# A change to a kernel

A Trainium2 kernel in raw Bass. Each change is traced through the code before it is run; then its result is given, and at the end why.

## The inputs

From the reference program:

~~~python
D_MODEL = 2048
BATCH = 1
SEQ = 512
DEPTH = 1
GRID_W = 64
ROPE_THETA = 10000.0
RMS_EPS = 1e-6
Q_BLOCK = 128
N_HEADS_A = 8
N_KV_A = 2
HEAD_DIM_A = 128
GROUPS_A = N_HEADS_A // N_KV_A
N_HEADS_B = 8
Q_LORA = 512
KV_LORA = 512
NOPE_DIM_B = 128
ROPE_DIM_B = 64
V_DIM_B = 128
QK_DIM_B = NOPE_DIM_B + ROPE_DIM_B
D_FF = ((8 * D_MODEL // 3 + 255) // 256) * 256
PLE_DIM = 256
COL_SIZES = (
    N_HEADS_A * HEAD_DIM_A,
    N_KV_A * HEAD_DIM_A,
    N_KV_A * HEAD_DIM_A,
    Q_LORA,
    KV_LORA,
    ROPE_DIM_B,
    D_MODEL,
    D_MODEL,
)
IN_COLS = sum(COL_SIZES)
SPLITS = tuple(int(s) for s in np.cumsum(COL_SIZES)[:-1])
kernel_name = "hybrid_gqa_mla_gated_encoder_block"
_drawn_inputs = setup_inputs
def setup_inputs(seed: int = 0) -> dict:
    key = jax.random.key(seed)
    ks = jax.random.split(key, 32)
    f32 = jnp.float32
    def w(k, shape, fan_in):
        return jax.random.normal(k, shape, f32) * (fan_in ** -0.5)
    def gain(k, n):
        return 1.0 + 0.02 * jax.random.normal(k, (DEPTH, n), f32)
    return {
        "x": jax.random.normal(ks[0], (BATCH, SEQ, D_MODEL), f32),
        "p": jax.random.normal(ks[1], (DEPTH, BATCH, SEQ, PLE_DIM), f32),
        "g_mix": gain(ks[2], D_MODEL),
        "w_in": w(ks[3], (DEPTH, D_MODEL, IN_COLS), D_MODEL),
        "q_norm_a": gain(ks[4], HEAD_DIM_A),
        "k_norm_a": gain(ks[5], HEAD_DIM_A),
        "q_a_norm": gain(ks[6], Q_LORA),
        "w_q_b": w(ks[7], (DEPTH, Q_LORA, N_HEADS_B * QK_DIM_B), Q_LORA),
        "kv_a_norm": gain(ks[8], KV_LORA),
        "w_kv_b": w(ks[9], (DEPTH, KV_LORA, N_HEADS_B * (NOPE_DIM_B + V_DIM_B)), KV_LORA),
        "w_a_out": w(ks[10], (DEPTH, N_HEADS_A * HEAD_DIM_A, D_MODEL), N_HEADS_A * HEAD_DIM_A),
        "w_b_out": w(ks[11], (DEPTH, N_HEADS_B * V_DIM_B, D_MODEL), N_HEADS_B * V_DIM_B),
        "w_o": w(ks[12], (DEPTH, D_MODEL, D_MODEL), D_MODEL),
        "g_ffn": gain(ks[13], D_MODEL),
        "w_gate_up": w(ks[14], (DEPTH, D_MODEL, 2 * D_FF), D_MODEL),
        "w_down": w(ks[15], (DEPTH, D_FF, D_MODEL), D_FF),
        "g_ple": gain(ks[16], D_MODEL),
        "w_ple_gate": w(ks[17], (DEPTH, D_MODEL, D_MODEL), D_MODEL),
        "w_ple_proj": w(ks[18], (DEPTH, PLE_DIM, D_MODEL), PLE_DIM),
        "g_ple_post": gain(ks[19], D_MODEL),
        "g_final": 1.0 + 0.02 * jax.random.normal(ks[20], (D_MODEL,), f32),
    }
def setup_inputs(seed=0):
    import zlib
    import numpy as np
    out = dict(_drawn_inputs(seed))
    spreads = {}
    factors = {'g_mix': 8.0,
     'q_norm_a': 8.0,
     'k_norm_a': 8.0,
     'q_a_norm': 8.0,
     'kv_a_norm': 8.0,
     'g_ffn': 4.1,
     'g_ple': 64.0,
     'g_ple_post': 55.248,
     'g_final': 8.263}
    for name, (base, spread) in spreads.items():
        noise = np.random.default_rng([zlib.crc32(name.encode()), seed]).standard_normal(out[name].shape)
        drawn = base * np.exp(spread * noise) if base else spread * noise
        out[name] = __import__('jax').numpy.asarray(drawn.astype(out[name].dtype))
    for name, factor in factors.items():
        out[name] = (out[name] * factor).astype(out[name].dtype)
    return out
~~~

## The kernel

This version passes the check below. Parts that the changes do not touch are left out, as marked.

~~~python
from contextlib import ExitStack
import numpy as np
import concourse.bass as bass
from concourse import mybir
F32 = mybir.dt.float32
F32R = mybir.dt.float32r
ALU = mybir.AluOpType
ACT = mybir.ActivationFunctionType
AX_X = mybir.AxisListType.X
P = 128
SEQ = 512
D = 2048
KD = D // P
HEADS, KV_HEADS, HD = 8, 2, 128
GROUP = HEADS // KV_HEADS
LORA = 512
KL = LORA // P
ROPE_B = 64
QK_B = 128 + ROPE_B
D_FF = 5632
CHUNKS = D_FF // 512
PLE = 256
EPS = 1e-6
GRID_W = 64
THETA = 10000.0
COLS = 256
KP = 4
RAW = 4
HL = 2
C_Q, C_K, C_V = 0, 1024, 1280
C_CQ, C_CKV, C_KR = 1536, 2048, 2560
C_GA, C_GB = 2688, 4736
N_QKV, N_GATE = 0, 28
N_LAT = N_GATE + 8 * 7
N_LAST_GATES = N_LAT + 16
N_FIRST_B = N_LAST_GATES + 6
N_B = N_FIRST_B + 2
N_MERGE = N_B + 16
N_WO = N_MERGE + 32
N_FF = N_WO + 32
N_FF_LOOP = N_FF + 4
N_FF_LAST = N_FF_LOOP + 24 * (CHUNKS - 1)
N_E = N_FF_LAST + 12
N_D = N_E + 4
N_PLE = N_D + 8
N_END = N_PLE + 32
G_GATE = 7
G_LAT = G_GATE + 14
G_FIRST_B = G_LAT + 5
G_B = G_FIRST_B + 1
G_MERGE = G_B + 16
G_WO = G_MERGE + 16
G_FF = G_WO + 8
G_FF_LOOP = G_FF + 1
G_FF_LAST = G_FF_LOOP + 12 * (CHUNKS - 1)
G_E = G_FF_LAST + 3
G_D = G_E + 8
G_PLE = G_D + 8
G_END = G_PLE + 8
G_MIX, G_FFN, G_PLEN, G_POST, G_FIN, G_QA, G_KVA, G_QN, G_KN = 0, 16, 32, 48, 64, 80, 84, 88, 89
GAINS = 90
OP_Q, OP_KR, OP_B = 4, 12, 13
OPS_B = 4
def build(nc, xT, pT, gains, tables, mats, w_in, w_qb, w_kvb, w_a, w_b, w_o, w_gu, w_dn, w_pg, w_pp, outT):
    with ExitStack() as ctx:
        def sb(name, shape, dt=F32):
            return ctx.enter_context(nc.sbuf_tensor(name, shape, dt))
        def sem(name):
            return ctx.enter_context(nc.semaphore(name))
# ... lines 70 to 72 left out
        res = sb("res", [P, KD, SEQ])
        tmp = sb("tmp", [P, 4, SEQ])
# ... lines 75 to 83 left out
        r0 = sb("r0", [P, 8, 2, SEQ], F32R)
        r1 = sb("r1", [P, 8, 2, SEQ], F32R)
        r3 = sb("r3", [P, 8, 2, SEQ], F32R)
        with nc.sbuf_tensor("r2", [P, 8, 2, SEQ], F32R) as r2:
            pass
        emb = sb("emb", [P, KD, SEQ])
        ident, ones = (cm[:, i, :] for i in range(2))
        ps = ctx.enter_context(nc.psum_tensor("ps", [P, 8, SEQ], F32))
        gates = nc.dram_tensor("gates", [2, KD, P, SEQ], F32, kind="Internal").ap()
        raw_in = [sem(f"raw_in{i}") for i in range(RAW)]
        w_hi_done, w_lo_done, piece_used = sem("w_hi_done"), sem("w_lo_done"), sem("piece_used")
        emptied = sem("emptied")
        x_in = [sem(f"x_in{i}") for i in range(4)]
        x_first = sem("x_first")
        x_again = [sem(f"x_again{i}") for i in range(2)]
        gains_in, mats_in, tables_in, p_in = sem("gains_in"), sem("mats_in"), sem("tables_in"), sem("p_in")
        gate_in = [sem(f"gate_in{i}") for i in range(2)]
        gate_out = [sem(f"gate_out{i}") for i in range(2)]
        u_hi, u_lo = sem("u_hi"), sem("u_lo")
        sq_done, acc_done, tot_done = sem("sq_done"), sem("acc_done"), sem("tot_done")
        log_done, root_done, refine, rstd_done = sem("log_done"), sem("root_done"), sem("refine"), sem("rstd_done")
        hsq, htot, hlog, hroot = sem("hsq"), sem("htot"), sem("hlog"), sem("hroot")
# ... lines 106 to 111 left out
        p_turned, pt_hi, pt_lo, pv_done = sem("p_turned"), sem("pt_hi"), sem("pt_lo"), sem("pv_done")
        o_hi, o_lo = sem("o_hi"), sem("o_lo")
        gate_sig = sem("gate_sig")
        mrg_sum, mrg_hi, mrg_lo = sem("mrg_sum"), sem("mrg_hi"), sem("mrg_lo")
# ... lines 116 to 130 left out
        def ff_pair(g):
            return (g - G_FF + 2) % 4
        def n_tile(k):
            return (r3 if k < 8 else r0)[:, k % 8]
        K_A, V_A, Q_A = [r2[:, 0], r2[:, 1]], [r2[:, 2], r2[:, 3]], r2[:, 4]
        PT_A = [r2[:, 5], r2[:, 6], r2[:, 7]]
        Q_B, PE_B, K_B, V_B, KR_B = (r1[:, i] for i in range(5))
        PT_B = [r1[:, 5], r1[:, 6], r1[:, 7]]
        PT_BANK = [4, 5, 7, 4]
        PT_BANK_B = [4, 5, 7, 3]
        PT_BANK_LAST = [4, 5, 7, 0]
        FIRST_K_BANK, FIRST_Q_BANK, FIRST_V_BANK = 2, 4, 6
        LOWER, UPPER = slice(0, ROPE_B), slice(ROPE_B, P)
        P_T = [r1[:, 4], r1[:, 5]]
        PROB = 8
        GATE_IN = [12, 8]
        LAST = N_PLE + 28
        LAST_HI, LAST_LO = r1[:, 0:4], r1[:, 4:8]
        TAIL_PAIR = [2 * ff_pair(G_PLE + 7), 2 * ff_pair(G_PLE + 8)]
        TAIL_SUM = [2 * ff_pair(G_PLE + 9), 2 * ff_pair(G_PLE + 10)]
        HALF = [slice(0, 256), slice(256, 512)]
# ... lines 152 to 155 left out
        def _(sp):
            def load(n, j, w, k0, col, cols=COLS):
                src = w[k0 * P:(k0 + KP) * P, :].rearrange("(k p) c -> p k c", p=P)[:, :, bass.ds(col, cols)]
                if not isinstance(n, int) or n >= RAW:
                    sp.wait_ge(w_lo_done, n - RAW + 1)
                sp.dma_start(raw[:, j, :, 0:cols], src).then_inc(raw_in[j], 16)
# ... lines 162 to 191 left out
            load(N_FIRST_B + 1, 3, w_qb, 0, 0)
            for j in range(2):
                load(N_B + j, j, w_in, 4 * j, C_GB + 7 * COLS)
            load(N_B + 2, 2, w_qb, 0, COLS, cols=P)
            load(N_B + 3, 3, w_kvb, 0, COLS)
            with sp.Fori(1, HEADS // 2) as i:
                for s in range(2):
                    cq, ckv = sp.snap(i * (2 * QK_B) + s * COLS), sp.snap(i * (2 * COLS) + s * COLS)
                    load(i * 4 + N_B + 2 * s, 2 * s, w_qb, 0, cq, cols=P if s else COLS)
                    load(i * 4 + N_B + 2 * s + 1, 2 * s + 1, w_kvb, 0, ckv)
            x_tiles = xT.rearrange("(k p) s -> p k s", p=P)
            with sp.Fori(0, 4) as i:
                for s in range(2):
                    col = sp.snap(i * (2 * COLS) + s * COLS)
                    t = sp.snap(i * 4 + 2 * s)
                    for b, w in enumerate((w_a, w_b)):
                        for j in range(2):
                            load(i * 8 + N_MERGE + 4 * s + 2 * b + j, 2 * b + j, w, 4 * j, col)
                    sp.wait_ge(gate_out[0], 16 * HEADS)
                    sp.wait_ge(gate_out[1], 16 * HEADS)
                    if s == 1:
                        sp.wait_ge(p_turned, 8 * HEADS)
                    sp.wait_ge(emptied, i * 4 + 2 * s + G_MERGE - 2)
                    for b in range(2):
                        sp.dma_start(res[:, GATE_IN[s] + 2 * b:GATE_IN[s] + 2 * b + 2, :],
                                     gates[b].rearrange("k p s -> p k s")[:, bass.ds(t, 2), :]
                                     ).then_inc(gate_in[s], 16)
            sp.wait_ge(op_lo, OP_B + OPS_B * HEADS)
            sp.dma_start(res[:, 0:8, :], x_tiles[:, 0:8, :]).then_inc(x_again[0], 16)
            for j in range(4):
                load(N_WO + j, j, w_o, 4 * j, 0)
            sp.wait_ge(emptied, G_WO)
            sp.dma_start(res[:, 8:16, :], x_tiles[:, 8:16, :]).then_inc(x_again[1], 16)
            with sp.Fori(1, 8) as g:
                col = sp.snap(g * COLS)
                for j in range(4):
                    load(g * 4 + N_WO + j, j, w_o, 4 * j, col)
            def group4(n, w, col):
                for j in range(4):
                    load(n + j, j, w, 4 * j, col)
# ... lines 232 to 264 left out
        def _(pe):
# ... lines 266 to 270 left out
            def piece(n, j, bank, xs, first, last, tiles=2, before=None):
                pe.wait_ge(w_lo_done, n + 1)
                s = j % HL
                for k, x in enumerate(xs):
                    if before:
                        before(k)
                    for t in range(tiles):
                        i = product(ps[:, bank + t, :], w_hi[:, s, k, P * t:P * t + P], w_lo[:, s, k, P * t:P * t + P],
                                    x, first and k == 0, last and k == len(xs) - 1)
                i.then_inc(piece_used, 1)
            def free(g, lag=2):
                if not isinstance(g, int) or g >= lag:
                    pe.wait_ge(emptied, g - lag + 1)
# ... lines 284 to 314 left out
            def turn_p(n, kt, banks):
                if kt == 0:
                    pe.wait_ge(p_done, n * 4 + 4)
                if kt == 3 and banks[3] == banks[0]:
                    pe.wait_ge(pt_lo, n * 4 + 1)
                for q in range(4):
                    i = nc.tensor.transpose(ps[:, banks[kt], q * P:(q + 1) * P],
                                            res[:, PROB + q, kt * P:(kt + 1) * P], ident)
                i.then_inc(p_turned, 1)
            def weigh(n, kt, v, pt):
                pe.wait_ge(pt_lo, n * 4 + kt + 1)
                product(ps[:, 6, :], v[:, 0, kt * P:(kt + 1) * P], v[:, 1, kt * P:(kt + 1) * P], pt[kt % 3],
                        kt == 0, kt == 3).then_inc(pv_done, 1)
# ... lines 328 to 380 left out
            gqa_head(HEADS - 1, 1, False)
            def u_group(n, j0, group, step=None):
                free(group)
                for j in range(4):
                    piece(n + j, j0 + j, 2 * (group % 2), u_pieces(j), j == 0, j == 3)
                    if step and j == 1:
                        step()
            u_group(N_LAT + 8, 0, G_LAT + 2, lambda: total(1, 6))
            u_group(N_LAT + 12, 0, G_LAT + 3)
            u_group(N_LAST_GATES, 0, G_LAT + 4, lambda: total(2, 7))
            def mla_q(h, odd):
                free(h * 2 + G_B)
                piece(h * 2 + N_B, 0, 2, [r2[:, k] for k in range(4)], True, True, tiles=1 if odd else 2)
            def mla_kv(h):
                free(h * 2 + G_B + 1)
                piece(h * 2 + N_B + 1, 1, 0, [r2[:, 4 + k] for k in range(4)], True, True)
            pe.wait_ge(u_lo, 24)
            pe.wait_ge(emptied, G_LAT + 4)
            for j in range(2):
# ... lines 400 to 414 left out
            def mla_head(pair, odd):
# ... lines 416 to 419 left out
                pe.wait_ge(op_lo, h * OPS_B + OP_B + OPS_B)
                mla_kv(h + 1)
                for kt in range(3):
                    turn_p(n, kt, PT_BANK_B)
                pe.wait_ge(emptied, h * 2 + G_B + 3)
                turn_p(n, 3, PT_BANK_B)
                weigh(n, 0, V_B, PT_B)
                weigh(n, 1, V_B, PT_B)
                pe.wait_ge(v_copied, h + 2)
                pe.wait_ge(emptied, h * 2 + G_B + 4)
                turn_v(res[:, 3, :], 0)
                weigh(n, 2, V_B, PT_B)
                weigh(n, 3, V_B, PT_B)
            mla_head(0, 0)
            mla_head(0, 1)
            with pe.Fori(1, HEADS // 2 - 1) as pair:
                mla_head(pair, 0)
                mla_head(pair, 1)
            mla_head(HEADS // 2 - 1, 0)
            def merge_group(pair, b, outputs_ready=None):
                free(pair * 2 + G_MERGE + b)
                r = (r3, r0)[b]
                for j in range(2):
                    if outputs_ready:
                        outputs_ready(j)
                    piece(pair * 4 + N_MERGE + 2 * b + j, j, 2 * (1 - b), [r[:, 4 * j + k] for k in range(4)],
                          j == 0, j == 1)
            mla_score(HEADS - 1, 0)
            pe.wait_ge(o_lo, HEADS)
            merge_group(0, 0)
            pe.wait_ge(op_lo, OP_B + OPS_B * HEADS)
            for kt in range(4):
                turn_p(15, kt, PT_BANK_LAST)
            for kt in range(4):
                weigh(15, kt, V_B, PT_B)
            def outputs_ready(j):
                pe.wait_ge(o_lo, HEADS + 4 * j + 4)
            merge_group(0, 1, outputs_ready)
            merge_group(1, 0)
            merge_group(1, 1)
            merge_group(2, 0)
            with pe.Fori(1, 3) as i:
                for s in range(2):
                    merge_group(i * 2 + s, 1)
                    merge_group(i * 2 + s + 1, 0)
            merge_group(6, 1)
            merge_group(7, 0)
            merge_group(7, 1)
            with pe.Fori(0, 4) as i:
                for s in range(2):
                    free(i * 2 + G_WO + s)
                    for j in range(4):
                        pe.wait_ge(mrg_lo, 2 * j + 2)
                        piece(i * 8 + N_WO + 4 * s + j, j, 2 * (1 - s), [m_tile(4 * j + k) for k in range(4)],
                              j == 0, j == 3)
# ... lines 475 to 556 left out
        def _(act):
            def copy(out, in_, scale=1.0):
                return nc.scalar.activation(out, in_, ACT.Copy, scale=scale)
            def whi(n, j):
                count = (n - j) * 4 + 16
                act.wait_ge(raw_in[j], count)
                if isinstance(n, int) and n >= LAST:
                    act.wait_ge(piece_used, N_D + 8)
                    copy(as_4_by_256(LAST_HI[:, j]), raw[:, j]).then_inc(w_hi_done, 1)
                    return
                if not isinstance(n, int) or n >= HL:
                    act.wait_ge(piece_used, n - HL + 1)
                copy(w_hi[:, j % HL], raw[:, j]).then_inc(w_hi_done, 1)
# ... lines 570 to 593 left out
            def op_split(out, in_, scale=1.0):
                copy(out[:, 0, :], in_, scale).then_inc(op_hi, 1)
            SA, SB = float(HD) ** -0.5, float(QK_B) ** -0.5
# ... lines 597 to 603 left out
            def pt_split(n, kt, pt, banks=PT_BANK):
                act.wait_ge(p_turned, n * 4 + kt + 1)
                if kt == 3:
                    act.wait_ge(pv_done, n * 4 + 1)
                elif kt == 0 and not (isinstance(n, int) and n == 0):
                    act.wait_ge(pv_done, n * 4)
                copy(pt[kt % 3][:, 0, :], ps[:, banks[kt], :]).then_inc(pt_hi, 1)
            def o_split(n, out):
                act.wait_ge(pv_done, n * 4 + 4)
                copy(out, ps[:, 6:7, :]).then_inc(o_hi, 1)
            def ln_exp_table():
                nc.scalar.preload_act_table_set("natural_log_exp_and_others")
# ... lines 616 to 735 left out
            def exps_scaled(n):
                def scaled(q):
                    act.wait_ge(rsum_done, n * 4 + q + 1)
                    copy(res[:, PROB + q, :], res[:, PROB + q, :], rrow[:, q:q + 1]).then_inc(p_done, 1)
                for q in range(4):
                    act.wait_ge(max_done, n * 4 + q + 1)
                    if q == 0:
                        act.wait_ge(p_turned, n * 4)
                    nc.scalar.activation(res[:, PROB + q, :], ps[:, 4 + q, :], ACT.Exp, bias=negmax[:, q:q + 1],
                                         accum_out=psumrow[:, q:q + 1]).then_inc(exp_done, 1)
                    if q:
                        scaled(q - 1)
                scaled(3)
            def mla_q_split(h):
                act.wait_ge(emptied, h * 2 + G_B + 1)
                act.wait_ge(scores, h * 4 + 4 * HEADS)
                op_split(Q_B, res[:, 0, :], SB)
            def mla_pe_split(pair, odd):
                act.wait_ge(roped, pair + 12)
                for rows in (LOWER, UPPER):
                    op_split(PE_B[rows], res[UPPER if odd else LOWER, 6, :], SB)
            def mla_k_split(n, bank=0):
                act.wait_ge(piece_used, n + 1)
                copy(K_B[:, 0, :], ps[:, bank, :]).then_inc(k_hi, 1)
            def mla_v_copy(bank=1):
                copy(res[:, 3, :], ps[:, bank, :]).then_inc(v_copied, 1)
            def mla_v_split(h, bank):
                act.wait_ge(v_turned, h + 3)
                act.wait_ge(pv_done, h * 4 + 4 * HEADS)
                op_split(V_B, ps[:, bank, :])
            whi(N_FIRST_B, 2)
            whi(N_FIRST_B + 1, 3)
            act.wait_ge(roped, 11)
            act.wait_ge(piece_used, N_LAST_GATES + 6)
            op_split(KR_B, res[:, 6, :])
            act.wait_ge(u_lo, 24)
            mla_k_split(N_FIRST_B, FIRST_K_BANK)
            mla_v_copy(FIRST_K_BANK + 1)
            whi(N_B, 0)
            whi(N_B + 1, 1)
            mla_v_split(0, FIRST_V_BANK)
            mla_q_split(0)
            mla_pe_split(0, 0)
            whi(N_B + 2, 2)
            whi(N_B + 3, 3)
            gate_sigmoid(HEADS - 1, 1, G_B + 1)
            ln_exp_table()
            def mla_head(pair, odd):
                h, j0 = pair * 2 + odd, 2 * odd
                n = h + HEADS
                b = h * 2 + N_B + 4
                exps_scaled(n)
                whi(b, j0)
                mla_q_split(h + 1)
                mla_pe_split(pair + odd, not odd)
                mla_k_split(h * 2 + N_B + 3)
                pt_split(n, 0, PT_B, PT_BANK_B)
                pt_split(n, 1, PT_B, PT_BANK_B)
                mla_v_copy()
                pt_split(n, 2, PT_B, PT_BANK_B)
                pt_split(n, 3, PT_B, PT_BANK_B)
                o_split(n, r0[:, bass.ds(h, 1), 0, :])
                mla_v_split(h + 1, 0)
                whi(b + 1, j0 + 1)
            with act.Fori(0, HEADS // 2 - 1) as pair:
                mla_head(pair, 0)
                mla_head(pair, 1)
            mla_head(HEADS // 2 - 1, 0)
            def merge_a(pair):
                whi(pair * 4 + N_MERGE + 2, 2)
                whi(pair * 4 + N_MERGE + 3, 3)
            def merge_b(pair, out):
                whi(pair * 4 + N_MERGE + 4, 0)
                whi(pair * 4 + N_MERGE + 5, 1)
                act.wait_ge(mrg_sum, pair + 1)
                copy(out, tmp[:, 0:2, :]).then_inc(mrg_hi, 1)
            exps_scaled(15)
            whi(N_MERGE + 2, 2)
            whi(N_MERGE + 3, 3)
            for kt in range(4):
                pt_split(15, kt, PT_B, PT_BANK_LAST)
            o_split(15, r0[:, 7:8, 0, :])
            with act.Fori(0, 2) as i:
                for s in range(2):
                    merge_b(i * 2 + s, r1[:, bass.ds(i * 4 + 2 * s, 2), 0, :])
                    merge_a(i * 2 + s + 1)
            for pair in range(4, 8):
                merge_b(pair, r2[:, 2 * pair - 8:2 * pair - 6, 0, :])
                if pair < 7:
                    merge_a(pair + 1)
            ln_exp_table()
            for g in range(8):
                for j in range(4):
                    whi(N_WO + 4 * g + 2 + j, (2 + j) % 4)
                for t in range(2):
                    k = 2 * g + t
                    act.wait_ge(emptied, G_WO + g + 1)
                    copy(n_tile(k)[:, 0, :], res[:, k, :], gn[:, G_FFN + k:G_FFN + k + 1]).then_inc(u_hi, 1)
                    square(24 + k, res[:, k, :], sq_b, emptied, G_WO + g + 1)
            def ff_gate(g):
# ... lines 836 to 932 left out
        def _(dve):
# ... lines 934 to 936 left out
            def wlo(n, j):
                dve.wait_ge(w_hi_done, n + 1)
                if isinstance(n, int) and n >= LAST:
                    dve.wait_ge(piece_used, N_D + 8)
                    tt(as_4_by_256(LAST_LO[:, j]), raw[:, j], as_4_by_256(LAST_HI[:, j]),
                       ALU.subtract).then_inc(w_lo_done, 1)
                    return
                tt(w_lo[:, j % HL], raw[:, j], w_hi[:, j % HL], ALU.subtract).then_inc(w_lo_done, 1)
# ... lines 945 to 949 left out
            def empty(out, bank, r, n):
                dve.wait_ge(piece_used, n + 1)
                tt(out, ps[:, bank:bank + 2, :], both(r), ALU.mult).then_inc(emptied, 1)
# ... lines 953 to 985 left out
            def op_split(idx, out, in_, scale=None):
                dve.wait_ge(op_hi, idx + 1)
                if scale is None:
                    tt(out[:, 1, :], in_, out[:, 0, :], ALU.subtract).then_inc(op_lo, 1)
                else:
                    stt(out[:, 1, :], in_, scale, out[:, 0, :], ALU.mult, ALU.subtract).then_inc(op_lo, 1)
            SA, SB = float(HD) ** -0.5, float(QK_B) ** -0.5
# ... lines 993 to 1006 left out
            def pt_split(n, kt, pt, banks=PT_BANK):
                dve.wait_ge(pt_hi, n * 4 + kt + 1)
                tt(pt[kt % 3][:, 1, :], ps[:, banks[kt], :], pt[kt % 3][:, 0, :], ALU.subtract).then_inc(pt_lo, 1)
            def o_split(n, out):
                dve.wait_ge(o_hi, n + 1)
                tt(out[:, :, 1, :], ps[:, 6:7, :], out[:, :, 0, :], ALU.subtract).then_inc(o_lo, 1)
# ... lines 1013 to 1122 left out
            def mla_q(h, odd):
                dve.wait_ge(op_hi, h * OPS_B + OP_B)
                dve.wait_ge(op_lo, h * OPS_B + OP_B)
                if odd:
                    dve.wait_ge(piece_used, h * 2 + N_B + 1)
                    tt(res[:, 0, :], ps[:, 2, :], rstd[:, 1, :], ALU.mult).then_inc(emptied, 1)
                else:
                    empty(res[:, 0:2, :], 2, 1, h * 2 + N_B)
            def mla_rotate(pair, before):
                rotate(pair + 11, res[:, 1:2, :], 2, res[:, 6:7, :], res[:, 7:8, :], ROPE_B // 2, pair * 4 + 28, before)
            def q_lo(idx):
                op_split(idx, Q_B, res[:, 0, :], SB)
            def pe_lo(idx, odd):
                src = UPPER if odd else LOWER
                dve.wait_ge(op_hi, idx + 2)
# ... lines 1138 to 1157 left out
            wlo(N_B + 3, 3)
            dve.wait_ge(gate_out[1], 16 * (HEADS - 1))
            dve.wait_ge(acc_done, 24)
            empty(tmp[:, 2:4, :], 0, 0, N_B + 1)
            def mla_head(pair, odd):
                h, j0 = pair * 2 + odd, 2 * odd
                n = h + HEADS
                b = h * 2 + N_B + 4
                base = h * OPS_B + OP_B + OPS_B
                softmax(n, False)
                mla_q(h + 1, not odd)
                dve.wait_ge(emptied, h * 2 + G_B + 3)
                if odd:
                    mla_rotate(pair + 1, base)
                wlo(b, j0)
                q_lo(base)
                pe_lo(base + 1, not odd)
                k_lo(h + 1)
                for kt in range(4):
                    pt_split(n, kt, PT_B, PT_BANK_B)
                o_split(n, r0[:, bass.ds(h, 1)])
                op_split(base + 3, V_B, ps[:, 0, :])
                wlo(b + 1, j0 + 1)
            with dve.Fori(0, HEADS // 2 - 1) as pair:
                mla_head(pair, 0)
                mla_head(pair, 1)
            mla_head(HEADS // 2 - 1, 0)
            def gated(out, bank, gate, n):
                dve.wait_ge(piece_used, n + 1)
                tt(out, ps[:, bank:bank + 2, :], gate, ALU.mult).then_inc(emptied, 1)
            def merge_a(pair, s):
                n = pair * 4 + N_MERGE
                wlo(n + 2, 2)
                wlo(n + 3, 3)
                if isinstance(pair, int) and pair == 0:
                    for kt in range(4):
                        pt_split(15, kt, PT_B, PT_BANK_LAST)
                dve.wait_ge(gate_in[s], pair * 16 + 32 - 16 * s)
                dve.wait_ge(w_lo_done, n + 4)
                gated(tmp[:, 0:2, :], 2, res[:, GATE_IN[s]:GATE_IN[s] + 2, :], n + 1)
            def merge_b(pair, s, out):
                n = pair * 4 + N_MERGE
                wlo(n + 4, 0)
                wlo(n + 5, 1)
                gated(tmp[:, 2:4, :], 0, res[:, GATE_IN[s] + 2:GATE_IN[s] + 4, :], n + 3)
                dve.wait_ge(mrg_hi, pair + 1)
                tt(out[:, :, 1, :], tmp[:, 0:2, :], out[:, :, 0, :], ALU.subtract).then_inc(mrg_lo, 1)
            softmax(15, False)
            merge_a(0, 0)
            o_split(15, r0[:, 7:8])
            with dve.Fori(0, 2) as i:
                for s in range(2):
                    merge_b(i * 2 + s, s, r1[:, bass.ds(i * 4 + 2 * s, 2)])
                    merge_a(i * 2 + s + 1, 1 - s)
            for pair in range(4, 8):
                merge_b(pair, pair % 2, r2[:, 2 * pair - 8:2 * pair - 6])
                if pair < 7:
                    merge_a(pair + 1, (pair + 1) % 2)
            def add_residual(d, pair, n):
                dve.wait_ge(piece_used, n + 1)
                r = res[:, 2 * d:2 * d + 2, :]
                tt(r, ps[:, 2 * pair:2 * pair + 2, :], r, ALU.add).then_inc(emptied, 1)
            for g in range(8):
                four(N_WO + 4 * g)
                dve.wait_ge(x_again[g // 4], 16)
                add_residual(g, (G_WO + g) % 2, N_WO + 4 * g + 3)
                dve.wait_ge(emptied, G_WO + g + 1)
                for k in (2 * g, 2 * g + 1):
                    gain_lo(n_tile(k), res[:, k, :], G_FFN + k, 24 + k)
# ... lines 1227 to 1334 left out
        def _(pool):
            def add_square(s, first, norm, sq):
                out = sums(norm)
                pool.wait_ge(sq_done, s + 1)
                if s == first:
                    if norm == 4:
                        pool.wait_ge(u_lo, 42)
                    elif norm:
                        pool.wait_ge(rstd_done, 4 if norm == 5 else norm)
                    nc.gpsimd.tensor_copy(out, sq[:, s % 2, :]).then_inc(acc_done, 1)
                else:
                    pool.wait_ge(acc_done, s)
                    nc.gpsimd.tensor_tensor(out, out, sq[:, s % 2, :], ALU.add).then_inc(acc_done, 1)
            sq_a, sq_b = tmp[:, 2:4, :], tab[:, 0:2, :]
            for norm, first, end in ((0, 0, 16), (1, 16, 20), (2, 20, 24)):
                for s in range(first, end):
                    add_square(s, first, norm, sq_a)
            with pool.Fori(0, 8) as i:
                pool.wait_ge(emptied, i * 2 + G_MERGE + 2)
                nc.gpsimd.tensor_tensor(tmp[:, 0:2, :], tmp[:, 0:2, :], tmp[:, 2:4, :], ALU.add).then_inc(mrg_sum, 1)
            for s in range(24, 40):
                add_square(s, 24, 3, sq_b)
            with pool.Fori(0, CHUNKS) as c:
                for half in range(2):
                    pool.wait_ge(emptied, c * 12 + G_FF + 2 + 2 * half)
                    pool.wait_ge(ff_act, c * 2 + half + 1)
                    nc.gpsimd.tensor_tensor(tmp[:, 2:4, :], tmp[:, 2:4, :], tmp[:, 0:2, :],
                                            ALU.mult).then_inc(ff_mul, 1)
            for norm, first in ((4, 40), (5, 56)):
                for s in range(first, first + 16):
# ... lines 1365 to 1379 left out
INPUTS = ["xT", "pT", "gains", "tables", "mats", "w_in", "w_qb", "w_kvb", "w_a", "w_b", "w_o", "w_gu", "w_dn",
# ... lines 1381 to 1413 left out
def kernel(**inputs):
# ... lines 1415 to 1417 left out
    tiles = ("g_mix", "g_ffn", "g_ple", "g_ple_post", "g_final", "q_a_norm", "kv_a_norm", "q_norm_a", "k_norm_a")
# ... lines 1419 to 1431 left out
    args = [nc.dram_tensor(k, given[k].shape, F32, kind="ExternalInput").ap() for k in INPUTS]
    out = nc.dram_tensor("outT", (D, SEQ), F32, kind="ExternalOutput").ap()
# ... lines 1434 to 1437 left out
~~~

## The check

Each version is built for the chip and then run in the instruction-level simulator with its race detector on. The run must end, and the outputs must be finite and agree with the reference within bounds. A version can fail by a data race, a semaphore race, a deadlock, NaN or inf, wrong values, a read of memory that it has not written, or a refusal by the build. The simulator fills memory that was never written with NaN and refuses most reads of bytes that still belong to an earlier tile.

## Change 1, to the kernel above

~~~diff
--- before.py
+++ after.py
@@ -35,8 +35,8 @@
 N_LAST_GATES = N_LAT + 16
 N_FIRST_B = N_LAST_GATES + 6
 N_B = N_FIRST_B + 2
-N_MERGE = N_B + 16
-N_WO = N_MERGE + 32
+N_MERGE = N_B + 32
+N_WO = N_MERGE + 16
 N_FF = N_WO + 32
 N_FF_LOOP = N_FF + 4
 N_FF_LAST = N_FF_LOOP + 24 * (CHUNKS - 1)
@@ -48,8 +48,8 @@
 G_LAT = G_GATE + 14
 G_FIRST_B = G_LAT + 5
 G_B = G_FIRST_B + 1
-G_MERGE = G_B + 16
-G_WO = G_MERGE + 16
+G_MERGE = G_B + 24
+G_WO = G_MERGE + 8
 G_FF = G_WO + 8
 G_FF_LOOP = G_FF + 1
 G_FF_LAST = G_FF_LOOP + 12 * (CHUNKS - 1)
@@ -90,6 +90,7 @@
         ident, ones = (cm[:, i, :] for i in range(2))
         ps = ctx.enter_context(nc.psum_tensor("ps", [P, 8, SEQ], F32))
         gates = nc.dram_tensor("gates", [2, KD, P, SEQ], F32, kind="Internal").ap()
+        gated_a = nc.dram_tensor("gated_a", [KD, P, SEQ], F32, kind="Internal").ap()
         raw_in = [sem(f"raw_in{i}") for i in range(RAW)]
         w_hi_done, w_lo_done, piece_used = sem("w_hi_done"), sem("w_lo_done"), sem("piece_used")
         emptied = sem("emptied")
@@ -99,6 +100,8 @@
         gains_in, mats_in, tables_in, p_in = sem("gains_in"), sem("mats_in"), sem("tables_in"), sem("p_in")
         gate_in = [sem(f"gate_in{i}") for i in range(2)]
         gate_out = [sem(f"gate_out{i}") for i in range(2)]
+        gate_a_in = [sem(f"gate_a_in{i}") for i in range(2)]
+        gated_a_out = [sem(f"gated_a_out{i}") for i in range(2)]
         u_hi, u_lo = sem("u_hi"), sem("u_lo")
         sq_done, acc_done, tot_done = sem("sq_done"), sem("acc_done"), sem("tot_done")
         log_done, root_done, refine, rstd_done = sem("log_done"), sem("root_done"), sem("refine"), sem("rstd_done")
@@ -137,13 +140,12 @@
         Q_B, PE_B, K_B, V_B, KR_B = (r1[:, i] for i in range(5))
         PT_B = [r1[:, 5], r1[:, 6], r1[:, 7]]
         PT_BANK = [4, 5, 7, 4]
-        PT_BANK_B = [4, 5, 7, 3]
-        PT_BANK_LAST = [4, 5, 7, 0]
         FIRST_K_BANK, FIRST_Q_BANK, FIRST_V_BANK = 2, 4, 6
         LOWER, UPPER = slice(0, ROPE_B), slice(ROPE_B, P)
         P_T = [r1[:, 4], r1[:, 5]]
         PROB = 8
         GATE_IN = [12, 8]
+        GATE_A = [12, 14]
         LAST = N_PLE + 28
         LAST_HI, LAST_LO = r1[:, 0:4], r1[:, 4:8]
         TAIL_PAIR = [2 * ff_pair(G_PLE + 7), 2 * ff_pair(G_PLE + 8)]
@@ -192,35 +194,72 @@
             load(N_FIRST_B + 1, 3, w_qb, 0, 0)
             for j in range(2):
                 load(N_B + j, j, w_in, 4 * j, C_GB + 7 * COLS)
+            def gate_a(i, s):
+                sp.dma_start(res[:, GATE_A[s]:GATE_A[s] + 2, :],
+                             gates[0].rearrange("k p s -> p k s")[:, bass.ds(i * 2, 2), :]).then_inc(gate_a_in[s], 16)
+            def at(col):
+                return col if isinstance(col, int) else sp.snap(col)
+            def gated_a_store(i, s):
+                sp.wait_ge(emptied, G_MERGE if isinstance(i, int) and i == 7 else i * 3 + G_B + 5)
+                sp.dma_start(gated_a.rearrange("k p s -> p k s")[:, bass.ds(i * 2, 2), :],
+                             tmp[:, 2 * s:2 * s + 2, :]).then_inc(gated_a_out[s], 16)
+            def head_loads(pair, odd):
+                n = pair * 8 + odd * 4 + N_B - 2
+                cq, ckv = at(pair * (2 * QK_B) + odd * COLS), at(pair * (2 * COLS) + odd * COLS)
+                load(n, 2, w_qb, 0, cq, cols=P if odd else COLS)
+                load(n + 1, 3, w_kvb, 0, ckv)
+                ca = at(pair * (2 * COLS) + (odd - 1) * COLS)
+                for j in range(2):
+                    load(n + 2 + j, j, w_a, 4 * j, ca)
             load(N_B + 2, 2, w_qb, 0, COLS, cols=P)
             load(N_B + 3, 3, w_kvb, 0, COLS)
-            with sp.Fori(1, HEADS // 2) as i:
-                for s in range(2):
-                    cq, ckv = sp.snap(i * (2 * QK_B) + s * COLS), sp.snap(i * (2 * COLS) + s * COLS)
-                    load(i * 4 + N_B + 2 * s, 2 * s, w_qb, 0, cq, cols=P if s else COLS)
-                    load(i * 4 + N_B + 2 * s + 1, 2 * s + 1, w_kvb, 0, ckv)
+            for j in range(2):
+                load(N_B + 4 + j, j, w_a, 4 * j, 0)
+            sp.wait_ge(gate_out[0], 16 * HEADS)
+            gate_a(0, 0)
+            head_loads(1, 0)
+            gate_a(1, 1)
+            head_loads(1, 1)
+            gated_a_store(0, 0)
+            gate_a(2, 0)
+            with sp.Fori(2, HEADS // 2) as pair:
+                for odd in range(2):
+                    head_loads(pair, odd)
+                    gated_a_store(pair * 2 + odd - 3, 1 - odd)
+                    gate_a(pair * 2 + odd - 1, 1 - odd)
+            for j in range(2):
+                load(N_B + 30 + j, 2 + j, w_a, 4 * j, 7 * COLS)
+            gated_a_store(5, 1)
+            gate_a(7, 1)
+            for j in range(2):
+                load(N_MERGE + j, j, w_b, 0, j * COLS)
+            gated_a_store(6, 0)
+            for j in range(2):
+                load(N_MERGE + 2 + j, 2 + j, w_b, 4, j * COLS)
+            gated_a_store(7, 1)
             x_tiles = xT.rearrange("(k p) s -> p k s", p=P)
-            with sp.Fori(0, 4) as i:
+            def merge_in(p, s):
+                for b, src in enumerate((gated_a, gates[1])):
+                    sp.dma_start(res[:, GATE_IN[s] + 2 * b:GATE_IN[s] + 2 * b + 2, :],
+                                 src.rearrange("k p s -> p k s")[:, bass.ds(p * 2, 2), :]).then_inc(gate_in[s], 16)
+            sp.wait_ge(gate_out[1], 16 * HEADS)
+            sp.wait_ge(gated_a_out[0], 16 * HEADS // 2)
+            merge_in(0, 0)
+            sp.wait_ge(p_turned, 8 * HEADS)
+            sp.wait_ge(gated_a_out[1], 16 * HEADS // 2)
+            merge_in(1, 1)
+            with sp.Fori(1, 4) as i:
                 for s in range(2):
                     col = sp.snap(i * (2 * COLS) + s * COLS)
-                    t = sp.snap(i * 4 + 2 * s)
-                    for b, w in enumerate((w_a, w_b)):
-                        for j in range(2):
-                            load(i * 8 + N_MERGE + 4 * s + 2 * b + j, 2 * b + j, w, 4 * j, col)
-                    sp.wait_ge(gate_out[0], 16 * HEADS)
-                    sp.wait_ge(gate_out[1], 16 * HEADS)
-                    if s == 1:
-                        sp.wait_ge(p_turned, 8 * HEADS)
-                    sp.wait_ge(emptied, i * 4 + 2 * s + G_MERGE - 2)
-                    for b in range(2):
-                        sp.dma_start(res[:, GATE_IN[s] + 2 * b:GATE_IN[s] + 2 * b + 2, :],
-                                     gates[b].rearrange("k p s -> p k s")[:, bass.ds(t, 2), :]
-                                     ).then_inc(gate_in[s], 16)
+                    for j in range(2):
+                        load(i * 4 + N_MERGE + 2 * s + j, 2 * s + j, w_b, 4 * j, col)
+                    sp.wait_ge(mrg_sum, i * 2 + s - 1)
+                    merge_in(i * 2 + s, s)
             sp.wait_ge(op_lo, OP_B + OPS_B * HEADS)
             sp.dma_start(res[:, 0:8, :], x_tiles[:, 0:8, :]).then_inc(x_again[0], 16)
             for j in range(4):
                 load(N_WO + j, j, w_o, 4 * j, 0)
-            sp.wait_ge(emptied, G_WO)
+            sp.wait_ge(mrg_sum, 8)
             sp.dma_start(res[:, 8:16, :], x_tiles[:, 8:16, :]).then_inc(x_again[1], 16)
             with sp.Fori(1, 8) as g:
                 col = sp.snap(g * COLS)
@@ -389,11 +428,14 @@
             u_group(N_LAT + 12, 0, G_LAT + 3)
             u_group(N_LAST_GATES, 0, G_LAT + 4, lambda: total(2, 7))
             def mla_q(h, odd):
-                free(h * 2 + G_B)
-                piece(h * 2 + N_B, 0, 2, [r2[:, k] for k in range(4)], True, True, tiles=1 if odd else 2)
+                pe.wait_ge(emptied, h * 3 + G_B - 1)
+                piece(h * 4 + N_B - 2, 2, 2, [r2[:, k] for k in range(4)], True, True, tiles=1 if odd else 2)
             def mla_kv(h):
-                free(h * 2 + G_B + 1)
-                piece(h * 2 + N_B + 1, 1, 0, [r2[:, 4 + k] for k in range(4)], True, True)
+                piece(h * 4 + N_B - 1, 3, 0, [r2[:, 4 + k] for k in range(4)], True, True)
+            def a_rows(j):
+                return [r3[:, 4 * j + k] for k in range(4)]
+            def b_rows(j):
+                return [r0[:, 4 * j + k] for k in range(4)]
             pe.wait_ge(u_lo, 24)
             pe.wait_ge(emptied, G_LAT + 4)
             for j in range(2):
@@ -420,51 +462,51 @@
                 pe.wait_ge(op_lo, h * OPS_B + OP_B + OPS_B)
                 mla_kv(h + 1)
                 for kt in range(3):
-                    turn_p(n, kt, PT_BANK_B)
-                pe.wait_ge(emptied, h * 2 + G_B + 3)
-                turn_p(n, 3, PT_BANK_B)
+                    turn_p(n, kt, PT_BANK)
+                pe.wait_ge(emptied, h * 3 + G_B + 3)
+                piece(h * 4 + N_B + 4, 0, 2, a_rows(0), True, False)
                 weigh(n, 0, V_B, PT_B)
+                turn_p(n, 3, PT_BANK)
                 weigh(n, 1, V_B, PT_B)
                 pe.wait_ge(v_copied, h + 2)
-                pe.wait_ge(emptied, h * 2 + G_B + 4)
+                pe.wait_ge(emptied, h * 3 + G_B + 4)
                 turn_v(res[:, 3, :], 0)
                 weigh(n, 2, V_B, PT_B)
-                weigh(n, 3, V_B, PT_B)
+                def last_weigh(k):
+                    if k == 2:
+                        weigh(n, 3, V_B, PT_B)
+                piece(h * 4 + N_B + 5, 1, 2, a_rows(1), False, True, before=last_weigh)
             mla_head(0, 0)
             mla_head(0, 1)
             with pe.Fori(1, HEADS // 2 - 1) as pair:
                 mla_head(pair, 0)
                 mla_head(pair, 1)
             mla_head(HEADS // 2 - 1, 0)
-            def merge_group(pair, b, outputs_ready=None):
-                free(pair * 2 + G_MERGE + b)
-                r = (r3, r0)[b]
-                for j in range(2):
-                    if outputs_ready:
-                        outputs_ready(j)
-                    piece(pair * 4 + N_MERGE + 2 * b + j, j, 2 * (1 - b), [r[:, 4 * j + k] for k in range(4)],
-                          j == 0, j == 1)
             mla_score(HEADS - 1, 0)
-            pe.wait_ge(o_lo, HEADS)
-            merge_group(0, 0)
             pe.wait_ge(op_lo, OP_B + OPS_B * HEADS)
-            for kt in range(4):
-                turn_p(15, kt, PT_BANK_LAST)
-            for kt in range(4):
-                weigh(15, kt, V_B, PT_B)
-            def outputs_ready(j):
-                pe.wait_ge(o_lo, HEADS + 4 * j + 4)
-            merge_group(0, 1, outputs_ready)
-            merge_group(1, 0)
-            merge_group(1, 1)
-            merge_group(2, 0)
-            with pe.Fori(1, 3) as i:
+            for j in range(2):
+                piece(N_B + 30 + j, 2 + j, 0, a_rows(j), j == 0, j == 1)
+            for kt in range(3):
+                turn_p(15, kt, PT_BANK)
+            pe.wait_ge(emptied, G_B + 23)
+            piece(N_MERGE, 0, 2, b_rows(0), True, False)
+            weigh(15, 0, V_B, PT_B)
+            turn_p(15, 3, PT_BANK)
+            weigh(15, 1, V_B, PT_B)
+            weigh(15, 2, V_B, PT_B)
+            pe.wait_ge(emptied, G_MERGE)
+            def last_weigh(k):
+                if k == 2:
+                    weigh(15, 3, V_B, PT_B)
+            piece(N_MERGE + 1, 1, 0, b_rows(0), True, False, before=last_weigh)
+            pe.wait_ge(o_lo, 2 * HEADS)
+            for p in range(2):
+                piece(N_MERGE + 2 + p, 2 + p, 2 * (1 - p), b_rows(1), False, True)
+            with pe.Fori(1, 4) as i:
                 for s in range(2):
-                    merge_group(i * 2 + s, 1)
-                    merge_group(i * 2 + s + 1, 0)
-            merge_group(6, 1)
-            merge_group(7, 0)
-            merge_group(7, 1)
+                    free(i * 2 + G_MERGE + s)
+                    for j in range(2):
+                        piece(i * 4 + N_MERGE + 2 * s + j, 2 * s + j, 2 * (1 - s), b_rows(j), j == 0, j == 1)
             with pe.Fori(0, 4) as i:
                 for s in range(2):
                     free(i * 2 + G_WO + s)
@@ -746,8 +788,8 @@
                     if q:
                         scaled(q - 1)
                 scaled(3)
-            def mla_q_split(h):
-                act.wait_ge(emptied, h * 2 + G_B + 1)
+            def mla_q_split(h, need):
+                act.wait_ge(emptied, need)
                 act.wait_ge(scores, h * 4 + 4 * HEADS)
                 op_split(Q_B, res[:, 0, :], SB)
             def mla_pe_split(pair, odd):
@@ -774,55 +816,50 @@
             whi(N_B, 0)
             whi(N_B + 1, 1)
             mla_v_split(0, FIRST_V_BANK)
-            mla_q_split(0)
+            mla_q_split(0, G_B + 1)
             mla_pe_split(0, 0)
             whi(N_B + 2, 2)
             whi(N_B + 3, 3)
             gate_sigmoid(HEADS - 1, 1, G_B + 1)
             ln_exp_table()
             def mla_head(pair, odd):
-                h, j0 = pair * 2 + odd, 2 * odd
+                h = pair * 2 + odd
                 n = h + HEADS
-                b = h * 2 + N_B + 4
+                b = h * 4 + N_B + 4
                 exps_scaled(n)
-                whi(b, j0)
-                mla_q_split(h + 1)
+                whi(b, 0)
+                mla_q_split(h + 1, h * 3 + G_B + 3)
                 mla_pe_split(pair + odd, not odd)
-                mla_k_split(h * 2 + N_B + 3)
-                pt_split(n, 0, PT_B, PT_BANK_B)
-                pt_split(n, 1, PT_B, PT_BANK_B)
+                mla_k_split(b - 1)
                 mla_v_copy()
-                pt_split(n, 2, PT_B, PT_BANK_B)
-                pt_split(n, 3, PT_B, PT_BANK_B)
+                whi(b + 1, 1)
+                for kt in range(3):
+                    pt_split(n, kt, PT_B)
+                whi(b + 2, 2)
+                pt_split(n, 3, PT_B)
                 o_split(n, r0[:, bass.ds(h, 1), 0, :])
                 mla_v_split(h + 1, 0)
-                whi(b + 1, j0 + 1)
+                whi(b + 3, 3)
             with act.Fori(0, HEADS // 2 - 1) as pair:
                 mla_head(pair, 0)
                 mla_head(pair, 1)
             mla_head(HEADS // 2 - 1, 0)
-            def merge_a(pair):
-                whi(pair * 4 + N_MERGE + 2, 2)
-                whi(pair * 4 + N_MERGE + 3, 3)
-            def merge_b(pair, out):
-                whi(pair * 4 + N_MERGE + 4, 0)
-                whi(pair * 4 + N_MERGE + 5, 1)
-                act.wait_ge(mrg_sum, pair + 1)
-                copy(out, tmp[:, 0:2, :]).then_inc(mrg_hi, 1)
             exps_scaled(15)
+            whi(N_MERGE, 0)
+            for kt in range(3):
+                pt_split(15, kt, PT_B)
+            whi(N_MERGE + 1, 1)
+            pt_split(15, 3, PT_B)
             whi(N_MERGE + 2, 2)
+            o_split(15, r0[:, 7:8, 0, :])
             whi(N_MERGE + 3, 3)
-            for kt in range(4):
-                pt_split(15, kt, PT_B, PT_BANK_LAST)
-            o_split(15, r0[:, 7:8, 0, :])
-            with act.Fori(0, 2) as i:
-                for s in range(2):
-                    merge_b(i * 2 + s, r1[:, bass.ds(i * 4 + 2 * s, 2), 0, :])
-                    merge_a(i * 2 + s + 1)
-            for pair in range(4, 8):
-                merge_b(pair, r2[:, 2 * pair - 8:2 * pair - 6, 0, :])
-                if pair < 7:
-                    merge_a(pair + 1)
+            for p in range(8):
+                if p != 1:
+                    whi(N_MERGE + 4 if p == 0 else N_MERGE + 2 * p + 2, (2 * p + 2) % 4 if p else 0)
+                if p:
+                    whi(N_MERGE + 5 if p == 1 else N_MERGE + 2 * p + 3, (2 * p + 3) % 4)
+                act.wait_ge(mrg_sum, p + 1)
+                copy((r1 if p < 4 else r2)[:, 2 * p % 8:2 * p % 8 + 2, 0, :], tmp[:, 0:2, :]).then_inc(mrg_hi, 1)
             ln_exp_table()
             for g in range(8):
                 for j in range(4):
@@ -1124,10 +1161,10 @@
                 dve.wait_ge(op_hi, h * OPS_B + OP_B)
                 dve.wait_ge(op_lo, h * OPS_B + OP_B)
                 if odd:
-                    dve.wait_ge(piece_used, h * 2 + N_B + 1)
+                    dve.wait_ge(piece_used, h * 4 + N_B - 1)
                     tt(res[:, 0, :], ps[:, 2, :], rstd[:, 1, :], ALU.mult).then_inc(emptied, 1)
                 else:
-                    empty(res[:, 0:2, :], 2, 1, h * 2 + N_B)
+                    empty(res[:, 0:2, :], 2, 1, h * 4 + N_B - 2)
             def mla_rotate(pair, before):
                 rotate(pair + 11, res[:, 1:2, :], 2, res[:, 6:7, :], res[:, 7:8, :], ROPE_B // 2, pair * 4 + 28, before)
             def q_lo(idx):
@@ -1159,60 +1196,75 @@
             dve.wait_ge(gate_out[1], 16 * (HEADS - 1))
             dve.wait_ge(acc_done, 24)
             empty(tmp[:, 2:4, :], 0, 0, N_B + 1)
+            def gated(out, bank, gate, n):
+                dve.wait_ge(piece_used, n + 1)
+                tt(out, ps[:, bank:bank + 2, :], gate, ALU.mult).then_inc(emptied, 1)
+            def gated_a_group(pair, s, bank, n):
+                dve.wait_ge(gate_a_in[s], pair * 16 + 16)
+                if isinstance(pair, int) and pair == 0:
+                    dve.wait_ge(gate_out[s], 16 * HEADS)
+                else:
+                    dve.wait_ge(gated_a_out[s], pair * 16)
+                gated(tmp[:, 2 * s:2 * s + 2, :], bank, res[:, GATE_A[s]:GATE_A[s] + 2, :], n)
             def mla_head(pair, odd):
-                h, j0 = pair * 2 + odd, 2 * odd
+                h = pair * 2 + odd
                 n = h + HEADS
-                b = h * 2 + N_B + 4
+                b = h * 4 + N_B + 4
                 base = h * OPS_B + OP_B + OPS_B
                 softmax(n, False)
                 mla_q(h + 1, not odd)
-                dve.wait_ge(emptied, h * 2 + G_B + 3)
+                wlo(b, 0)
+                dve.wait_ge(emptied, h * 3 + G_B + 3)
                 if odd:
                     mla_rotate(pair + 1, base)
-                wlo(b, j0)
                 q_lo(base)
                 pe_lo(base + 1, not odd)
                 k_lo(h + 1)
-                for kt in range(4):
-                    pt_split(n, kt, PT_B, PT_BANK_B)
+                wlo(b + 1, 1)
+                for kt in range(3):
+                    pt_split(n, kt, PT_B)
+                wlo(b + 2, 2)
+                pt_split(n, 3, PT_B)
                 o_split(n, r0[:, bass.ds(h, 1)])
                 op_split(base + 3, V_B, ps[:, 0, :])
-                wlo(b + 1, j0 + 1)
-            with dve.Fori(0, HEADS // 2 - 1) as pair:
+                gated_a_group(pair, odd, 2, b + 1)
+                wlo(b + 3, 3)
+            mla_head(0, 0)
+            mla_head(0, 1)
+            with dve.Fori(1, HEADS // 2 - 1) as pair:
                 mla_head(pair, 0)
                 mla_head(pair, 1)
             mla_head(HEADS // 2 - 1, 0)
-            def gated(out, bank, gate, n):
-                dve.wait_ge(piece_used, n + 1)
-                tt(out, ps[:, bank:bank + 2, :], gate, ALU.mult).then_inc(emptied, 1)
-            def merge_a(pair, s):
-                n = pair * 4 + N_MERGE
-                wlo(n + 2, 2)
-                wlo(n + 3, 3)
-                if isinstance(pair, int) and pair == 0:
-                    for kt in range(4):
-                        pt_split(15, kt, PT_B, PT_BANK_LAST)
-                dve.wait_ge(gate_in[s], pair * 16 + 32 - 16 * s)
-                dve.wait_ge(w_lo_done, n + 4)
-                gated(tmp[:, 0:2, :], 2, res[:, GATE_IN[s]:GATE_IN[s] + 2, :], n + 1)
-            def merge_b(pair, s, out):
-                n = pair * 4 + N_MERGE
-                wlo(n + 4, 0)
-                wlo(n + 5, 1)
-                gated(tmp[:, 2:4, :], 0, res[:, GATE_IN[s] + 2:GATE_IN[s] + 4, :], n + 3)
-                dve.wait_ge(mrg_hi, pair + 1)
+            softmax(15, False)
+            wlo(N_MERGE, 0)
+            for kt in range(3):
+                pt_split(15, kt, PT_B)
+            gated_a_group(3, 1, 0, N_MERGE - 1)
+            wlo(N_MERGE + 1, 1)
+            pt_split(15, 3, PT_B)
+            wlo(N_MERGE + 2, 2)
+            o_split(15, r0[:, 7:8])
+            wlo(N_MERGE + 3, 3)
+            def merge_lo(p):
+                out = (r1 if p < 4 else r2)[:, 2 * p % 8:2 * p % 8 + 2]
+                dve.wait_ge(mrg_hi, p + 1)
                 tt(out[:, :, 1, :], tmp[:, 0:2, :], out[:, :, 0, :], ALU.subtract).then_inc(mrg_lo, 1)
-            softmax(15, False)
-            merge_a(0, 0)
-            o_split(15, r0[:, 7:8])
-            with dve.Fori(0, 2) as i:
-                for s in range(2):
-                    merge_b(i * 2 + s, s, r1[:, bass.ds(i * 4 + 2 * s, 2)])
-                    merge_a(i * 2 + s + 1, 1 - s)
-            for pair in range(4, 8):
-                merge_b(pair, pair % 2, r2[:, 2 * pair - 8:2 * pair - 6])
-                if pair < 7:
-                    merge_a(pair + 1, (pair + 1) % 2)
+            for p in range(8):
+                s = p % 2
+                if p > 1:
+                    wlo(N_MERGE + 2 * p + 2, (2 * p + 2) % 4)
+                if p:
+                    wlo(N_MERGE + (5 if p == 1 else 2 * p + 3), 1 if p == 1 else (2 * p + 3) % 4)
+                dve.wait_ge(gate_in[s], 32 * (p // 2) + 32)
+                if p:
+                    dve.wait_ge(mrg_sum, p)
+                else:
+                    dve.wait_ge(gated_a_out[1], 16 * HEADS // 2)
+                gated(tmp[:, 2:4, :], 2 * (1 - s), res[:, GATE_IN[s] + 2:GATE_IN[s] + 4, :],
+                      N_MERGE + (2 + p if p < 2 else 2 * p + 1))
+                if p == 0:
+                    wlo(N_MERGE + 4, 0)
+                merge_lo(p)
             def add_residual(d, pair, n):
                 dve.wait_ge(piece_used, n + 1)
                 r = res[:, 2 * d:2 * d + 2, :]
@@ -1349,9 +1401,14 @@
             for norm, first, end in ((0, 0, 16), (1, 16, 20), (2, 20, 24)):
                 for s in range(first, end):
                     add_square(s, first, norm, sq_a)
-            with pool.Fori(0, 8) as i:
-                pool.wait_ge(emptied, i * 2 + G_MERGE + 2)
-                nc.gpsimd.tensor_tensor(tmp[:, 0:2, :], tmp[:, 0:2, :], tmp[:, 2:4, :], ALU.add).then_inc(mrg_sum, 1)
+            for p in range(8):
+                pool.wait_ge(emptied, G_MERGE + p + 1)
+                if p:
+                    pool.wait_ge(mrg_lo, p)
+                else:
+                    pool.wait_ge(gated_a_out[0], 16 * HEADS // 2)
+                nc.gpsimd.tensor_tensor(tmp[:, 0:2, :], tmp[:, 2:4, :],
+                                        res[:, GATE_IN[p % 2]:GATE_IN[p % 2] + 2, :], ALU.add).then_inc(mrg_sum, 1)
             for s in range(24, 40):
                 add_square(s, 24, 3, sq_b)
             with pool.Fori(0, CHUNKS) as c:
~~~

### Trace

1. The diff in order.
 - Constants: N_MERGE and G_MERGE move, with N_WO and G_WO recomputed.
 - New DRAM `gated_a`; four new semaphores, `gate_a_in` and `gated_a_out`.
 - `PT_BANK_B` and `PT_BANK_LAST` go; `GATE_A = [12, 14]` arrives.
 - SP: head loads interleaved with w_a pieces, gate loads to res[12:16], stores from tmp, then `merge_in`.
 - PE: MLA piece numbers 4 per head; A-branch products in banks 2/3 inside each head; the merge does w_b only.
 - ACT: whi order, `mla_q_split` wait, `mla_v_copy` earlier, merge copies unrolled.
 - DVE: `gated_a_group`, peeled first heads, new merge loop.
 - Pool: sum of tmp[2:4] and res into tmp[0:2].

2. Constants. N_B = 108, N_MERGE = 140, N_WO = 156 (before: 124 and 156). G_B = 27, G_MERGE = 51, G_WO = 59 (before: 43 and 59). Everything later is unmoved. N_B and N_MERGE are multiples of 4, so `(n - j) * 4 + 16` still matches slot j.

3. Piece numbers. Head h on PE uses q(h+1) = 4h+110, kv = 4h+111, A pieces 4h+112 and 4h+113. h=0: 110 to 113; h=3: 122 to 125; h=6: 134 to 137. Then 138, 139 and 140 to 155. SP loads 110 to 113, then `head_loads(1,0)` at 114, up to `head_loads(3,1)` at 134 to 137, with `ca` = (2·pair+odd-1)·COLS, the A group one behind the head. ACT's whi and DVE's wlo take 4h+112 to 4h+115. All three agree.

4. `emptied`. `mla_q_split(0, G_B+1)` and the final gate leave 29 before head 0. Each head adds q (3h+30), k (3h+31) and A (3h+32). h=0: 30, 31, 32; h=3: 39, 40, 41; h=6: 48, 49, 50. Group 7 of A gives 51 = G_MERGE, and eight merges give 59 = G_WO. `k_lo` is partly left out; its increment follows from the old waits G_B+3 and G_B+4. Every new wait fits this count.

5. `mla_rotate` keeps `pair * 4 + 28`, which equals the old `emptied` count. Is it a stale wait? `rotate` is left out. If it is `emptied`, pair 1 asks 32 where q(2) now gives 33. `dve.wait_ge(emptied, h * 3 + G_B + 3)` stands in front of the call and covers 33, so a weak value there does no harm.

6. Banks. The A piece enters banks 2/3 after `emptied` 3h+30, when q was read. `mla_q(h+1)` waits 3h+29, which for h=1 is 32, A of head 0 read. kv writes banks 0/1 after `op_lo` for the V split and, from the previous head, `v_copied`. Transpose 3 now reuses bank 4: `turn_p` waits `pt_lo` n*4+1, after both engines read it. The next scores follow `weigh(n, 3)`, which waits `pt_lo` n*4+4. Accumulating groups open in bank 2, 3 and 6 are in different banks, so no first flag clears another's bits; the Trainium skill's PSUM page puts that clearing at one 2 KiB bank.

7. Removed wait `o_lo >= HEADS` before reading r3. Can head 0 read r3[:,7] early? DVE wrote it for n=7 before its MLA part. PE waits `emptied` 30 and `w_lo_done` 113, both from later DVE instructions. The Trainium skill calls the VectorE queue strict FIFO, and its two-SBUF/PSUM writes precede these several instructions back. Nothing printed puts that split later.

8. res[12:16] filled much earlier. Could latents or x still be there? `gate_a(0, 0)` follows load 113, which waits `w_lo_done` 110, hence whi(109). ACT does whi(108) only after `act.wait_ge(u_lo, 24)`. So the latent splits are complete. The printed MLA code uses res 0, 1, 3, 6, 7 and 8:12 only. Hidden scratch in this part cannot be judged.

9. Gate and store rings. Slot 0: gates 0, 2, 4, 6; slot 1: 1, 3, 5, 7. `gate_a(2,0)` follows store 0, which waits `emptied` 32. Middle trip pair=2, odd=1: store 2, gate 4; pair=3, odd=1: store 4, gate 6; after the loop store 5, gate 7. DVE waits `gate_a_in` 16·pair+16 and `gated_a_out` 16·pair before overwriting tmp. The first use waits `gate_out[s]` 128, so the sigmoid stores are finished. One DMA is in flight per semaphore each time.

10. Deadlock in the heads. SP must issue 116 and 117 for head 1's A: they wait `w_lo_done` 113 and 114, head 0's first two wlo. Load 119 waits 116, after head 0's A gating, whose gate was issued before. Store 0 waits 32 after loads 120, 121 (`w_lo_done` 117, 118, head 1); head 1 needs only gate 1, already issued. ACT's whi(b+2) needs piece b, issued by PE before transpose 3; whi(b+3) needs piece b+1, whose `weigh(n, 3)` depends only on the earlier `pt_split`. No cycle.

11. Head 15. Pieces 138, 139 go to banks 0/1 after `op_lo` 45. Piece 140 waits `emptied` 50; 141 waits 51. DVE's gating between splits 2 and 3 needs 139 and gate 7, which SP issues after `emptied` 47. whi(141) needs 139 and precedes split 3; whi(143) follows `o_split`, whose `pv_done` 64 comes inside piece 141. 140/142 hold w_b rows 0 and 4 at column 0, bank 2; 141/143 column 256, bank 0. DVE reads them at n=142 and 143.

12. Merge. p=0: DVE waits `gate_in[0]` 32 and `gated_a_out[1]` 64 before tmp[2:4]; Pool waits `emptied` 52 and `gated_a_out[0]` 64 before tmp[0:2]. p=4: DVE waits `mrg_sum` 4, Pool `mrg_lo` 4, piece 149, bank 2. p=7: piece 155, wlo 156 and 157, matching the later section. `merge_in(2,0)` waits `mrg_sum` 1, `merge_in(7,1)` waits 6; both readers of the slot are done. `gate_in` asks 32, 64, 96, 128, two DMAs each. Could SP stall? Load 148 waits `w_lo_done` 145, given at p=1; 151 waits 148... index 147, given at p=2. Fine.

13. Correction to step 12: load 151 waits value 148, index 147, wlo at p=2, before that trip's gating. It stays open-ended nowhere. Pool touches SBUF only, legal. r1 is overwritten at p=0 after piece 142, past all weigh reads; r2 after the last latent product. x reaches res[8:16] after `mrg_sum` 8.

14. Weighing. No fault appears in counts, slots, banks or sums. The riskiest new access is the early gate DMA into res[12:16], closed by the load wait behind `u_lo` 24 in step 8; next is the stale-looking rotate argument, covered by DVE's own wait. A pass is expected, with residual doubt on unseen scratch use.

Verdict before the run: it passes the check (chance of passing: 80 in 100).

### Result

The version passed the check. It also gave the right result on a Trainium2 chip.

## Why change 1 passed

A near version deadlocked:

~~~text
DeadlockException: Deadlock detected!
simulate(): machine quiescent with 5 timeline(s) still parked — deadlock:
  Core 0: DVE waits for SP, SP waits for DVE.
  The program has branches, so an instruction said to be still to come may never run.
  Core 0: DVE is stuck at I-10108 (EventSemaphore, just before kernel.py:1200): gate_in0 (Sem119) is 0 and must be >= 32. SP I-411 (DMACopy, kernel.py:242) would add 16, but comes 2 instructions after I-408, where SP is stuck; 3 more instructions would add to it.
[cut]
~~~

From that version to this one:

~~~diff
--- before.py
+++ after.py
@@ -198,14 +198,16 @@
                 sp.dma_start(res[:, GATE_A[s]:GATE_A[s] + 2, :],
                              gates[0].rearrange("k p s -> p k s")[:, bass.ds(i * 2, 2), :]).then_inc(gate_a_in[s], 16)
+            def at(col):
+                return col if isinstance(col, int) else sp.snap(col)
             def gated_a_store(i, s):
-                sp.wait_ge(emptied, i * 3 + G_B + 5)
+                sp.wait_ge(emptied, G_MERGE if isinstance(i, int) and i == 7 else i * 3 + G_B + 5)
                 sp.dma_start(gated_a.rearrange("k p s -> p k s")[:, bass.ds(i * 2, 2), :],
                              tmp[:, 2 * s:2 * s + 2, :]).then_inc(gated_a_out[s], 16)
             def head_loads(pair, odd):
                 n = pair * 8 + odd * 4 + N_B - 2
-                cq, ckv = sp.snap(pair * (2 * QK_B) + odd * COLS), sp.snap(pair * (2 * COLS) + odd * COLS)
+                cq, ckv = at(pair * (2 * QK_B) + odd * COLS), at(pair * (2 * COLS) + odd * COLS)
                 load(n, 2, w_qb, 0, cq, cols=P if odd else COLS)
                 load(n + 1, 3, w_kvb, 0, ckv)
-                ca = sp.snap(pair * (2 * COLS) + (odd - 1) * COLS)
+                ca = at(pair * (2 * COLS) + (odd - 1) * COLS)
                 for j in range(2):
                     load(n + 2 + j, j, w_a, 4 * j, ca)
@@ -216,10 +218,9 @@
             sp.wait_ge(gate_out[0], 16 * HEADS)
             gate_a(0, 0)
-            with sp.Fori(1, 2) as pair:
-                head_loads(pair, 0)
-                gate_a(pair * 2 - 1, 1)
-                head_loads(pair, 1)
-                gated_a_store(pair * 2 - 2, 0)
-                gate_a(pair * 2, 0)
+            head_loads(1, 0)
+            gate_a(1, 1)
+            head_loads(1, 1)
+            gated_a_store(0, 0)
+            gate_a(2, 0)
             with sp.Fori(2, HEADS // 2) as pair:
                 for odd in range(2):
~~~

The easiest place to break is `gated_a_store(7, 1)`. A full head adds three to `emptied`, so stores 0 to 6 fit `i * 3 + G_B + 5`: 32 for store 0, 50 for store 6. Group 7 has no q and k steps for a next head. Its gating brings `emptied` from 50 to `G_MERGE` = 51, while the formula asks 7·3 + 27 + 5 = 53.

The near version used the formula for store 7 too. Count 52 comes only from DVE's first merge `gated`, behind `dve.wait_ge(gate_in[s], 32 * (p // 2) + 32)`. SP issues the DMAs that raise `gate_in[0]` in `merge_in(0, 0)`, after store 7. SP waits for DVE and DVE for SP: the message's pair, with `gate_in0` at 0 and needing 32. The message as printed does not name SP's semaphore at I-408. The count does: 53 cannot be reached while DVE is held at `gate_in0`, so SP cannot pass store 7's wait on `emptied`. The other lines that differ unroll a loop of one trip, `sp.Fori(1, 2)`, into the same loads, store and gate DMAs in the same order, so they do not remove this fault.

The line that keeps it right is `sp.wait_ge(emptied, G_MERGE if isinstance(i, int) and i == 7 else i * 3 + G_B + 5)`. The value 51 is met, and it still follows DVE's write of tmp[2:4]. The deciding rule comes from the code: a wait must not exceed the count reachable without the waiter's own later work. The simulator and the chip run both passed.

The trace in hindsight. The forecast was right, but no step tested the wait of store 7, the near version's fault. Step 4 did count `emptied` to 51 = G_MERGE, which decides it, but "Every new wait fits this count" set no store wait beside it. Step 9 followed the stores only as far as store 5, and step 12 relied on them to reach `gated_a_out[1]` 64 without asking whether store 7 can issue.

Step 12 is false in "Load 148 waits `w_lo_done` 145, given at p=1": value 145 is index 144, given by `wlo(N_MERGE + 4, 0)` at p == 0. Its conclusion stands.

Steps 5, 7 and 8 touched left-out lines: the body of `rotate`, the place of the r3 split for n=7, and scratch use. The pass settles the forecast's doubt about them for this run only, not each argument.

To carry over. When a change makes a semaphore threshold an affine function of a loop index, evaluate it at the peeled last item, where some increments are missing, and check that the count is reachable before anything the waiting queue issues later.
